# A change to a kernel

A Trainium2 kernel in raw Bass. Each change is traced through the code before it is run; then its result is given, and at the end why.

## The inputs

From the reference program:

~~~python
D_MODEL = 2048
BATCH = 1
SEQ = 256
DEPTH = 1
MIX_WIDTH = D_MODEL
POOL_WIDTH = MIX_WIDTH // 2
POOL_WINDOWS = (2, 4, 8, 16)
POOL_GROUP = POOL_WIDTH // len(POOL_WINDOWS)
ATTN_WIDTH = MIX_WIDTH - POOL_WIDTH
HEAD_DIM = 128
N_HEADS = ATTN_WIDTH // HEAD_DIM
DILATED_PATTERNS = ((128, 1), (512, 4), (2048, 16))
MAX_WINDOW = max(w for w, _ in DILATED_PATTERNS)
Q_BLOCK = 128
IN_WIDTH = POOL_WIDTH + 3 * ATTN_WIDTH
D_FF = 4 * D_MODEL
NORM_EPS = 1e-6
N_BRANCH = 4
BRANCH_WIDTH = 512
EPS = 1e-6
N_MOD = 6
DA_HEADS = 4
DA_QK_DIM = 64
DA_V_DIM = 128
N_BUCKETS = 32
MAX_DISTANCE = 128
ML_HEADS = 4
ML_DIM = 128
ML_CONV = 4
GLA_HEADS = 4
GLA_DK = 64
GLA_DV = 128
GLA_RANK = 16
GLA_TAU = 16.0
CHUNK = 64
S5_CH = 16
S5_GROUPS = BRANCH_WIDTH // S5_CH
S5_STATE = 64
FFN_HIDDEN = -(-(8 * D_MODEL) // (3 * 256)) * 256
DA_QK_W = DA_HEADS * 2 * DA_QK_DIM
DA_V_W = DA_HEADS * DA_V_DIM
ML_W = ML_HEADS * ML_DIM
GLA_K_W = GLA_HEADS * GLA_DK
GLA_V_W = GLA_HEADS * GLA_DV
def setup_inputs(seed=0):
    out = dict(first_inputs(seed))
    for name, value in second_inputs(seed + 1).items():
        if name != "x":
            out[name + "_2"] = value
    return out
def setup_inputs(seed=0):
    import zlib
    import numpy as np
    out = dict(_drawn_inputs(seed))
    spreads = {}
    factors = {'ada_b_2': 3.315,
     'norm_g_2': 7.569,
     'gla_ba_2': 6.012,
     's5_a_re_2': 64.0,
     's5_a_im_2': 64.0,
     's5_log_dt_2': 64.0,
     's5_b_re_2': 64.0,
     's5_b_im_2': 64.0,
     's5_c_re_2': 64.0,
     's5_c_im_2': 64.0,
     's5_glu_b_2': 64.0,
     'b_gate_2': 36.443,
     'rel_bias_2': 7.784}
    for name, (base, spread) in spreads.items():
        noise = np.random.default_rng([zlib.crc32(name.encode()), seed]).standard_normal(out[name].shape)
        drawn = base * np.exp(spread * noise) if base else spread * noise
        out[name] = __import__('jax').numpy.asarray(drawn.astype(out[name].dtype))
    for name, factor in factors.items():
        out[name] = (out[name] * factor).astype(out[name].dtype)
    return out
~~~

## The kernel

This version passes the check below. Parts that the changes do not touch are left out, as marked.

~~~python
from contextlib import ExitStack
import numpy as np
import concourse.bass as bass
from concourse import mybir
F32 = mybir.dt.float32
F32R = mybir.dt.float32r
ALU = mybir.AluOpType
ACT = mybir.ActivationFunctionType
AX_X = mybir.AxisListType.X
P = 128
S = 256
D = 2048
KT = D // P
TT = S // P
EPS = 1e-6
NEG = -1e30
UK = 2
COLS = 512
FT = COLS // P
RAW = 4
LEAD = 4
# ... lines 22 to 24 left out
FFN = 5632
MLP_SUPER = D_FF // COLS
FFN_SUPER = FFN // COLS
R_IN, R_OUT, R_MLP, R_IN2, R_GATE, R_OUT2, R_FFN = 0, 8, 12, 44, 56, 76, 80
H_IN, H_OUT, H_MLP, H_IN2, H_GATE, H_OUT2, H_FFN = 0, 7, 11, 51, 61, 77, 79
def out_evicted(i):
    return H_OUT + i // 2 + 2
OUT_GROUPS = [(0, 0), (1, 0), (0, 1), (1, 1), (2, 0), (2, 1), (3, 0), (3, 1)]
UG = UA // 2
# ... lines 34 to 37 left out
POOL_PAD = max(POOL_WINDOWS)
# ... lines 39 to 41 left out
IN_ORDER = (2, 6, 4, 3, 5, 1, 0, 7)
# ... lines 43 to 60 left out
BR_HEADS = 4
# ... lines 62 to 94 left out
CW = P + S
SMALL_UNITS = 4
SMALL_K = KT // SMALL_UNITS
# ... lines 98 to 114 left out
CONST = {}
# ... lines 116 to 154 left out
    for part, n in enumerate(("s5_b_re_2", "s5_b_im_2")):
# ... lines 156 to 163 left out
    for at, col, n in ((0, COL_GATES, BR_HEADS), (32, COL_GATES + BR_HEADS, BR_HEADS), (64, COL_GLA_A, GLA_RANK)):
# ... lines 165 to 168 left out
    cols = [w[:, in2_col(c):in2_col(c) + COLS].reshape(UA // 2, WIDE_K, P, 2, WIDE_COLS).transpose(3, 0, 2, 1, 4) for c in WIDE]
# ... lines 170 to 172 left out
    cols = [w[:, IN_ORDER[p] * COLS:(IN_ORDER[p] + 1) * COLS].reshape(UA // 2, WIDE_K, P, 2, WIDE_COLS).transpose(3, 0, 2, 1, 4)
            for p in IN_WIDE]
# ... lines 175 to 179 left out
    for qt, (at, keys) in enumerate(((0, P), (P, S))):
# ... lines 181 to 218 left out
def two_blocks(nc, a, consts, columns, x_by_dim, s5_in, s5_blocks, small_in, wide_in1, wide_in2, out):
    ctx = ExitStack()
    def sb(name, shape, dt=F32):
        return ctx.enter_context(nc.sbuf_tensor(name, shape, dt))
    sem = {n: ctx.enter_context(nc.semaphore(n)) for n in SEMS}
    x_in = [ctx.enter_context(nc.semaphore(f"x_in{i}")) for i in range(4)]
    raw_landed = [ctx.enter_context(nc.semaphore(f"raw_landed{i}")) for i in range(RAW)]
    ada_landed = [ctx.enter_context(nc.semaphore(f"ada_landed{i}")) for i in range(ADA_RING)]
    drained = [sem["drained0"], sem["drained1"]]
# ... lines 228 to 232 left out
    hid_hi = sb("hid_hi_part", [P, 2, FT, S], F32R)
    hid_lo = sb("hid_lo_part", [P, 2, FT, S], F32R)
    w_raw = sb("w_raw", [P, RAW, UK, COLS])
# ... lines 236 to 243 left out
    mod_parts = sb("mod_parts", [P, 4, ADA_COLS // QUAD])
    mod_total = sb("mod_total", [QUAD, ADA_COLS // QUAD])
    gains = sb("gains", [P, P])
    gain5, gain6, gain7, gain8 = (gains[:, i * KT:(i + 1) * KT] for i in range(1, 5))
    gain_rows = arena[:, 71, 0:P]
    sums = sb("token_sums", [P, 6, TT, 4])
    tok_var, tok_guess, tok_inv = (sb(n, [P, 8 * TT]) for n in ("tok_var", "tok_guess", "tok_inv"))
    st = sb("st", [P, 2, 16])
    lam = arena[:, 52, :].rearrange("p (a b) -> p a b", a=4)
    lam_prod = arena[:, 53, 0:2 * DA_DIM].rearrange("p (a b) -> p a b", a=2)
    lam_s = sb("lam_s", [P, 8])
    bias_all = sb("bias_table", [P, BR_HEADS])
# ... lines 256 to 261 stand in the diff
    BT = sb("BT", [P, TT, BR_HEADS])
    s5c = [sb(n, [P, 16, S5_CH]) for n in ("s5c_re", "s5c_im")]
    s5pow = [sb(n, [P, 8, 16]) for n in ("s5pow_re", "s5pow_im")]
    s5v = sb("s5v", [P, 16, 16])
    gain_scratch = nc.dram_tensor("gain_scratch", [2, D], F32, kind="Internal")
# ... lines 267 to 272 left out
    def C(name, rows=P, lo=0, n=None):
        at, w = CONST[name]
# ... lines 275 to 278 left out
    def T(t, n=None):
        return arena[:, t, :] if n is None else arena[:, t:t + n, :]
# ... lines 281 to 283 left out
    def held(buf, u):
        return flat(buf[:, u]).rearrange("p (k n) -> p k n", k=UK)
# ... lines 286 to 304 left out
    def span(t, off, n):
        return arena[:, :, :].rearrange("p a b -> p (a b)")[:, t * S + off:t * S + off + n]
    pool_bufs = [span(40, 2 * (POOL_PAD + S) * i, 2 * (POOL_PAD + S)).rearrange("p (a b) -> p a b", a=2) for i in range(2)]
    x_tok = flat(x[:, :, :]).rearrange("p (t d) -> p t d", t=TT)
    def tok(t, n):
        return span(t, 0, TT * n).rearrange("p (t d) -> p t d", t=TT)
    def part(c):
        return slice(c * COLS, (c + 1) * COLS)
# ... lines 313 to 315 left out
    Y_TOK, SCALED_TOK = tok(32, D), tok(0, D)
    MIX_TOK, ACC_TOK, LAST_TOK = tok(0, D), tok(0, D), tok(32, D)
    wide = span(48, 0, D)
# ... lines 319 to 323 left out
    def quad(q):
        return slice(q * QUAD, (q + 1) * QUAD)
    XT = 16
# ... lines 327 to 332 stand in the diff
    SUM_X, SUM_MLP, SUM_MID, SUM_Y, SUM_MIX, SUM_FFN, SUM_POOL, SUM_HEADS = range(8)
    SUM_BRANCH = {1: SUM_POOL, 2: SUM_HEADS}
    def inverse(i, t):
        return tok_inv[:, TT * i + t:TT * i + t + 1]
# ... lines 337 to 349 left out
    def _(sp):
        def load_x(i):
            k0, k1 = X_PIECES[i]
            sp.dma_start(T(XT + k0, k1 - k0), x_by_dim[:, k0:k1]).then_inc(x_in[i], 16)
# ... lines 354 to 356 left out
        def load(R, j, src, cond=True):
            if cond:
                sp.wait_ge(sem["lo_ready"], R * 8 + (j - RAW + 1))
            sp.dma_start(w_raw[:, j % RAW], src).then_inc(raw_landed[j % RAW], 16)
        def load_gate_rows(g):
            sp.wait_ge(sem["gate_bias"], g + 1)
            sp.dma_start(gate_raw, a["b_gate_2"][0][g // 4, part(g % 4)].partition_broadcast(P)).then_inc(sem["gate_rows_in"], 16)
# ... lines 364 to 376 left out
        first = slice(IN_ORDER[0] * COLS, (IN_ORDER[0] + 1) * COLS)
# ... lines 378 to 425 left out
            sp.wait_ge(sem["lo_ready"], in2_before(3, q))
            for k in range(0, SMALL_K, UK):
                sp.dma_start(small(w_raw, q)[:, k:k + UK], small_in[q, :, k:k + UK]).then_inc(raw_landed[q], 16)
        for c, q in IN2_UNITS:
# ... lines 430 to 434 left out
            else:
                col = in2_col(c)
                if (c, q) >= (4, 0):
                    sp.wait_ge(sem["lo_ready"], in2_before(c, q))
# ... lines 439 to 451 left out
        for q in range(2 * UA):
            col = 0 if q < UA else FFN
# ... lines 454 to 464 left out
        R = R_FFN + 2 + 3 * (FFN_SUPER - 3)
        for j in range(6 * UA):
            ada(ADA_LAST, j, G_FFN, ada_cols(G_FFN))
            c, q = FFN_SUPER - 3 + j // (3 * UA), j % (3 * UA)
            if q < 2 * UA:
                col = (c + 1) * COLS + (0 if q < UA else FFN)
                load(R, j, w_ffn_in[q % UA, :, :, col:col + COLS])
            else:
                n, k = (q - 2 * UA) // UB, q % UB
                load(R, j, w_ffn_out[UB * c + k, :, :, n * COLS:(n + 1) * COLS])
# ... lines 475 to 485 stand in the diff
            return nc.tensor.matmul(o, w, r, start=start, stop=stop, skip_group_check=True)
        def unit(R, j, s, hi, lo, k0, first, last, ftiles=FT):
            pe.wait_ge(sem["lo_ready"], R * 8 + (j + 1))
            slot = j % LEAD
            for f in range(ftiles):
                o = SETS[s][f // 2][:, (f % 2) * S:(f % 2 + 1) * S]
                cols = slice(f * P, (f + 1) * P)
                for k in range(UK):
                    mm(o, w_hi[:, slot, k, cols], hi[:, k0 + k], start=first and k == 0 and f % 2 == 0, stop=False)
                    mm(o, w_hi[:, slot, k, cols], lo[:, k0 + k], start=False, stop=False)
                    m = mm(o, w_lo[:, slot, k, cols], hi[:, k0 + k], start=False, stop=last and k == UK - 1)
            m.then_inc(sem["unit_done"], 1)
        def early_unit(j, s, last):
# ... lines 499 to 509 left out
            pe.wait_ge(sem["hi_ready"], R_IN * 8 + (j + 1))
            for k in range(1 if j == 0 else 0, UK):
                high(k)
            pe.wait_ge(sem["lo_ready"], R_IN * 8 + (j + 1))
# ... lines 514 to 519 left out
            pe.wait_ge(sem["lo_ready"], R * 8 + (j + 1))
# ... lines 521 to 528 left out
        def token_half(j, s, t, hi, lo, k0, first, last, keep=0):
# ... lines 530 to 536 left out
        def chunk(R, j0, H, s, hi=hop_hi, lo=hop_lo, nu=UA, ftiles=FT, ready=None, between=None):
# ... lines 538 to 544 left out
        def token_chunk(R, j0, H, s, hi=hop_hi, lo=hop_lo, nu=UA, ready=None, between=None):
# ... lines 546 to 557 left out
                pe.wait_ge(sem["lo_ready"], in2_done(c, q))
# ... lines 559 to 571 left out
                pe.wait_ge(sem["lo_ready"], R_IN * 8 + UA * p + q + 1)
# ... lines 573 to 703 left out
        def down(R, j0, H, s0, par, ready, between=None):
# ... lines 705 to 726 left out
        R, H = R_MLP + 29, H_MLP + 35
# ... lines 728 to 742 left out
        def staggered_chunk(n, R, H, src, between=None):
# ... lines 744 to 749 left out
                        pe.wait_ge(sem["lo_ready"], R * 8 + (q + 1))
# ... lines 751 to 762 left out
        def tiled_down(R, j0, H, hi, lo, before_last=None):
# ... lines 764 to 769 left out
                        pe.wait_ge(sem["lo_ready"], R * 8 + (j0 + q + 1))
# ... lines 771 to 776 left out
                        m.then_inc(sem["half_done"], 1)
# ... lines 778 to 790 left out
            pe.wait_ge(sem["lo_ready"], in2_done(3, q))
# ... lines 792 to 1001 left out
            pe.wait_ge(sem["lo_ready"], R_OUT2 * 8 + (3 * UA + q + 1))
            m = token_half(3 * UA + q, 1, 0, hop_hi, hop_lo, UK * q, False, q == UA - 1)
        m.then_inc(sem["half_done"], 1)
# ... lines 1005 to 1011 left out
        def ffn_step(R, H, at, par, m, between=None):
# ... lines 1013 to 1019 left out
        R, H = R_FFN + 2 + 6 * PAIRS, H_FFN + 1 + 6 * PAIRS
# ... lines 1021 to 1035 left out
    def _(act):
        def copy(o, i, scale=1.0):
            return nc.scalar.activation(o, i, ACT.Copy, scale=scale)
        def split(R, j, first=False, cols=COLS):
# ... lines 1040 to 1042 left out
            copy(w_hi[:, j % LEAD, :, 0:cols], w_raw[:, j % RAW, :, 0:cols]).then_inc(sem["hi_ready"], 1)
        def held_split(R, j):
            act.wait_ge(raw_landed[j % RAW], (R * (8 // RAW) + j // RAW) * 16 + 16)
            copy(held(hid_hi, j), w_raw[:, j % RAW]).then_inc(sem["hi_ready"], 1)
# ... lines 1047 to 1066 left out
            act.wait_ge(sem["tok_var"], k)
            cols = slice(TT * i, TT * (i + n))
            inverse_root(tok_guess[:, cols], tok_var[:, cols]).then_inc(sem["tok_guess"], 1)
        def evict_turned(n, c, banks, scale, bias=None):
# ... lines 1071 to 1080 left out
        def then(ins):
            chained[0] += 1
            ins.then_inc(sem["act_chain"], 1)
            act.wait_ge(sem["act_chain"], chained[0])
        def inverse_root(o, v):
            return nc.scalar.activation(o, v, ACT.Abs_reciprocal_sqrt)
# ... lines 1087 to 1105 left out
                copy(w_hi[:, 0, 1], w_raw[:, 0, 1]).then_inc(sem["hi_ready"], 1)
            else:
                split(R_IN, b, first=b < LEAD)
        def first_mixer(u):
# ... lines 1110 to 1115 left out
                    m.then_inc(sem["tok_sums"], 1)
# ... lines 1117 to 1130 left out
            for h in range(HEADS):
                if u == SCORES_AT[h] + 1:
                    act.wait_ge(sem["a_negmax"], h + 1)
                    e = span(46, CW * (h % 2), CW)
                    for qt, cols in enumerate((slice(0, P), slice(P, CW))):
                        m = nc.scalar.activation(e[:, cols], e[:, cols], ACT.Exp, scale=A_SCALE,
                                                 bias=st[:, h % 2, 2 + qt:3 + qt])
# ... lines 1138 to 1146 left out
            for i, first in enumerate((0, 2)):
                if u == (57, 59)[i]:
                    for g, bank in zip(POOL_ORDER[first:first + 2], ((4, 5), (6, 7))[i]):
                        act.wait_ge(sem["pool_psum"], POOL_ORDER.index(g) + 1)
                        for f in range(2):
                            m = nc.scalar.activation(T(2 * g + f), PS[bank][:, f * S:(f + 1) * S], ACT.Copy,
                                                     scale=vec("pool_scale", 2 * g + f))
# ... lines 1154 to 1220 left out
            copy(hid_hi[:, par], T(HID_T, FT)).then_inc(sem["hid_hi"], 1)
# ... lines 1222 to 1225 left out
            i.then_inc(sem["hid_hi"], 1)
        for j in range(UA):
            split(R_MLP, j + LEAD)
            if j == 0:
                act.wait_ge(drained[1], H_MLP + 1)
                token_square(SUM_MLP, 3, x_tok, 40).then_inc(sem["tok_sums"], 1)
# ... lines 1232 to 1255 left out
        def both_squares():
            act.wait_ge(drained[0], H_IN2)
            act.wait_ge(sem["s_spilled"], 16 * S5_TILES)
            token_square(SUM_MID, 0, x_tok, 16)
            act.wait_ge(sem["half_gained"], 1)
            return token_square(SUM_Y, 0, Y_TOK, 20)
        def half_square(n, t, spare):
# ... lines 1263 to 1276 stand in the diff
            copy(hop_hi[:, 2 * b:2 * b + 2, cols], T(XT + 2 * b, 2)[:, :, cols]).then_inc(sem["hop_hi"], 1)
        def act_rest_pair(n, c, gain, shift):
            act.wait_ge(sem["x_turned"], TURNED[n] + 2 * STAGGER + c - 1)
            act.wait_ge(sem["xT_ready"], KEPT[n] + 2 * STAGGER + 2 * (c - 2))
            for f in range(2):
                k = FT * c + f
                m = nc.scalar.activation(T(XT + k), PS[(4, 6)[c % 2]][:, f * S:(f + 1) * S],
                                         ACT.Identity, scale=gain[:, k:k + 1], bias=mod[:, shift * KT + k:shift * KT + k + 1])
# ... lines 1285 to 1301 left out
        def act_turned_half(n, t, b, gain, shift):
            act.wait_ge(sem["x_turned"], TURNED[n] + STAGGER * t + b + 1)
            act.wait_ge(sem["xT_ready"], KEPT[n] + STAGGER * t + b)
            for k in range(2 * b, 2 * b + 2):
                m = nc.scalar.activation(T(XT + k)[:, t * P:(t + 1) * P], PS[4 + b][:, (k % 2) * P:(k % 2 + 1) * P], ACT.Identity,
                                         scale=gain[:, k:k + 1], bias=mod[:, shift * KT + k:shift * KT + k + 1])
# ... lines 1308 to 1314 left out
        half_square(3, 0, 8).then_inc(sem["tok_sums"], 1)
# ... lines 1316 to 1324 left out
        half_square(3, 1, 28).then_inc(sem["tok_sums"], 1)
# ... lines 1326 to 1332 left out
        def projection_unit(c, q):
            ahead = in2_ahead(c, q)
            slot = ahead[1] % LEAD
            at = UA * ahead[0] + ahead[1] + (UA - LEAD if ahead[0] == 3 else 0)
# ... lines 1337 to 1339 left out
                copy(small(w_hi, slot), small(w_raw, slot)).then_inc(sem["hi_ready"], 2)
            else:
                copy(w_hi[:, slot], w_raw[:, slot]).then_inc(sem["hi_ready"], 1)
# ... lines 1343 to 1371 left out
        for h in range(BR_HEADS):
            c = 4 + h
            for q in range(UA):
                projection_unit(c, q)
                wide_lo(c, q)
                if q in (1, 2):
# ... lines 1378 to 1380 left out
                    for qt, cols in enumerate((slice(0, P), slice(P, CW))):
                        i = nc.scalar.activation(e[:, cols], e[:, cols], ACT.Exp, bias=st[:, 0, 2 * m + qt:2 * m + qt + 1],
                                                 accum_out=st[:, 1, 2 * m + qt:2 * m + qt + 1])
# ... lines 1384 to 1489 left out
        def last_steps(u):
# ... lines 1491 to 1495 left out
            if u == 2:
                act.wait_ge(sem["s_glu_psum"], 1)
                for f in range(4):
                    m = nc.scalar.activation(T(28 + f), PS[4 + f // 2][:, (f % 2) * S:(f % 2 + 1) * S], ACT.Sigmoid,
                                             bias=vec("s5_glu_b_2", f))
                m.then_inc(sem["s_glu"], 1)
        for i in range(4):
            source = (0, 4, 0, 24)[i]
            for j in range(40):
                split(R_GATE + 5 * i, j + LEAD)
                if j == (4 if i == 3 else 0):
# ... lines 1507 to 1509 left out
                    copy(hid_hi[:, 0], T(source, FT)).then_inc(sem["op_hi"], 1)
# ... lines 1511 to 1540 left out
                    copy(hop_hi[:, UK * b:UK * b + UK], T(16 + UK * b, UK)).then_inc(sem["merged_hi"], 1)
        def mix_square(c, t, junk):
# ... lines 1543 to 1551 stand in the diff
                act.wait_ge(sem["merged_turned"], 4)
                for b in range(2):
                    copy(hop_hi[:, 12 + 2 * b:14 + 2 * b], halves(PS[5 + b][:])).then_inc(sem["merged_hi"], 1)
            if j % UA == UA - 1:
                c = j // UA
                for t in range(TT):
                    m = mix_square(c, t, span(24, t * COLS, COLS))
                m.then_inc(sem["mix_read"], 1)
# ... lines 1560 to 1577 stand in the diff
        hi_half(7, 0, 1)
        act_turned_half(7, 0, 2, gain7, 3)
# ... lines 1580 to 1591 stand in the diff
            hi_half(7, 1, b + 1)
        def product_hi(par, m):
            act.wait_ge(sem["hid_turned"], m + MLP_SUPER)
            copy(hid_hi[:, par], T(PROD_T, FT)).then_inc(sem["hid_hi"], 1)
# ... lines 1596 to 1616 left out
        R, m = R_FFN + 2 + 6 * PAIRS, 2 * PAIRS + MLP_SUPER
# ... lines 1618 to 1628 left out
        inverse_root(tok_guess[:, TT * SUM_MID:TT * SUM_MID + 1], tok_var[:, TT * SUM_MID:TT * SUM_MID + 1])
        for j in range(UA - LEAD):
            split(R + 6, j + LEAD)
        for c in range(2):
            act.wait_ge(drained[c], R_END_H)
            token_square(SUM_FFN, c, ACC_TOK, (24, 28)[c])
        def final_square(n, t, spare):
            act.wait_ge(sem["half_added"], 4 + 2 * t + n - 2 + 1)
# ... lines 1637 to 1645 stand in the diff
        steps = [0]
        def then(ins):
            steps[0] += 1
            ins.then_inc(sem["dve_chain"], 1)
            dve.wait_ge(sem["dve_chain"], steps[0])
        def stt(o, i0, scalar, i1, op0, op1, **k):
            return V.scalar_tensor_tensor(o, i0, scalar, i1, op0, op1, **k)
        def split(R, j, cols=COLS):
            dve.wait_ge(sem["hi_ready"], R * 8 + (j + 1))
            V.tensor_tensor(w_lo[:, j % LEAD, :, 0:cols], w_raw[:, j % RAW, :, 0:cols],
                            w_hi[:, j % LEAD, :, 0:cols].bitcast(F32), ALU.subtract).then_inc(sem["lo_ready"], 1)
# ... lines 1657 to 1662 stand in the diff
            dve.wait_ge(sem["unit_done"], R * 8 + (j + 1))
            for t in range(TT):
                m = V.tensor_tensor(at[:, t, part(c)], SETS[s][t][:], at[:, t, part(c)], ALU.add)
            m.then_inc(drained[s], 1)
        def newton(o, v, guess):
# ... lines 1668 to 1673 stand in the diff
            then(V.reduce_sum(v, sums[:, i], axis=AX_X))
            V.tensor_scalar(v, v, 1.0 / D, EPS, ALU.mult, ALU.add).then_inc(sem["tok_var"], 1)
        def token_inverse(k, i, n=1):
            cols = slice(TT * i, TT * (i + n))
            dve.wait_ge(sem["tok_guess"], k)
            then(newton(tok_inv[:, cols], tok_var[:, cols], tok_guess[:, cols]))
        def branch_lo(first, n, name):
            for k in range(first, first + n):
                i = HOP[1] + (k + BRANCH_TILES // 2) % BRANCH_TILES if k < BRANCH_TILES else HOP[2] + k - BRANCH_TILES
                dve.wait_ge(sem["hop_hi"], i + 1)
                stt(hop_lo[:, k], T(k), vec(name, k % BRANCH_TILES), hop_hi[:, k].bitcast(F32),
                    ALU.mult, ALU.subtract).then_inc(sem["hop_ready"], 1)
# ... lines 1686 to 1692 left out
        def add_branch(i):
            c, half = OUT_GROUPS[i]
# ... lines 1695 to 1699 left out
        def lo_pair(n, b):
            dve.wait_ge(sem["hop_hi"], HOP[n] + 2 * (b + 1))
            V.tensor_tensor(hop_lo[:, 2 * b:2 * b + 2], T(XT + 2 * b, 2), hop_hi[:, 2 * b:2 * b + 2].bitcast(F32),
                            ALU.subtract).then_inc(sem["hop_ready"], 2)
# ... lines 1704 to 1706 left out
        V.memset(bias_all[:], 1.0).then_inc(sem["dve_chain"], 1)
        steps[0] += 1
        dve.wait_ge(sem["dve_chain"], 1)
# ... lines 1710 to 1766 left out
        def first_mixer(u):
            for h in range(HEADS):
# ... lines 1769 to 1780 left out
                if u == SCORES_AT[h] + 2:
                    dve.wait_ge(sem["a_exp"], h + 1)
                    for qt, cols in enumerate(QT):
                        m = stt(s[:, cols], s[:, cols], 1.0, C("count")[:, cols], ALU.mult, ALU.mult,
                                accum_out=stat[:, 4 + qt:5 + qt])
# ... lines 1786 to 1790 left out
        def pool_end(g):
            dve.wait_ge(sem["pool_summed"], POOL_ORDER.index(g) + 1)
            u, total = T(2 * g, 2), pool_bufs[POOL_BUFS[g][-1]]
            scale = C("poolfix", lo=g * POOL_PAD, n=POOL_PAD).unsqueeze(1).to_broadcast([P, 2, POOL_PAD])
# ... lines 1795 to 1890 left out
                token_variance(1, SUM_X, sem["tok_sums"], 1)
# ... lines 1892 to 1932 left out
            dve.wait_ge(sem["hid_hi"], m + 1)
# ... lines 1934 to 1948 left out
                token_variance(2, SUM_MLP, sem["tok_sums"], 2)
# ... lines 1950 to 1956 left out
            dve.wait_ge(sem["hid_hi"], m + 1)
# ... lines 1958 to 1992 left out
        def lo_half(n, t, b):
            cols = slice(t * P, (t + 1) * P)
            dve.wait_ge(sem["hop_hi"], HOP[n] + STAGGER * t + b + 1)
            V.tensor_tensor(hop_lo[:, 2 * b:2 * b + 2, cols], T(XT + 2 * b, 2)[:, :, cols],
                            hop_hi[:, 2 * b:2 * b + 2, cols].bitcast(F32), ALU.subtract).then_inc(sem["hop_ready"], 1)
# ... lines 1998 to 2017 left out
        def last_part(n, t):
            k = 2 * t + n - 2
            if t == 0:
                dve.wait_ge(sem["half_done"], n - 1)
            else:
                dve.wait_ge(sem["unit_done"], (R_MLP + 29) * 8 + 20 + UB * (n - 1))
            V.tensor_tensor(x_tok[:, t, part(n)], SETS[n % 2][t][:], x_tok[:, t, part(n)], ALU.add).then_inc(sem["half_added"], 1)
            dve.wait_ge(sem["half_added"], k + 1)
# ... lines 2026 to 2051 stand in the diff
        split(R_IN2, 1)
        lo_half(5, 0, 1)
        last_part(3, 1)
# ... lines 2055 to 2062 stand in the diff
        mid_scaled(0, part(2))
        turned_half(5, 1, 1, gain5, 0)
# ... lines 2065 to 2067 left out
        turned_half(5, 1, 3, gain5, 0)
        lo_half(5, 1, 2)
# ... lines 2070 to 2075 stand in the diff
            dve.wait_ge(sem["hi_ready"], in2_done(*ahead))
            if ahead[0] == 3:
                V.tensor_tensor(small(w_lo, slot), small(w_raw, slot), small(w_hi, slot).bitcast(F32),
                                ALU.subtract).then_inc(sem["lo_ready"], 2)
            else:
                V.tensor_tensor(w_lo[:, slot], w_raw[:, slot], w_hi[:, slot].bitcast(F32), ALU.subtract).then_inc(sem["lo_ready"], 1)
# ... lines 2082 to 2178 left out
        def mlstm_scores(h):
# ... lines 2180 to 2182 left out
            for qt, cols in enumerate(QT):
                m = stt(e[:, cols], PS[5][:, cols], ML_SCALE, e[:, cols], ALU.mult, ALU.mult,
                        accum_out=st[:, 1, 4 + qt:5 + qt])
# ... lines 2186 to 2357 left out
        for i in range(4):
            R, H = R_GATE + 5 * i, H_GATE + 4 * i
            source = (0, 4, 0, 24)[i]
            for j in range(40):
# ... lines 2362 to 2364 left out
                if j == (5 if i == 3 else 1):
                    dve.wait_ge(sem["op_hi"], i + 1)
                    V.tensor_tensor(hid_lo[:, 0], T(source, FT), hid_hi[:, 0].bitcast(F32),
                                    ALU.subtract).then_inc(sem["hid_ready"], 1)
# ... lines 2369 to 2383 left out
                if i == 3 and 0 <= b < 6:
                    dve.wait_ge(sem["merged_hi"], b + 1)
                    V.tensor_tensor(hop_lo[:, UK * b:UK * b + UK], T(16 + UK * b, UK), hop_hi[:, UK * b:UK * b + UK].bitcast(F32),
# ... lines 2387 to 2404 stand in the diff
        for j in range(4 * UA - LEAD):
            split(R_OUT2, j + LEAD)
            if j == 3:
                dve.wait_ge(sem["merged_hi"], UA)
                for b in range(2):
                    V.tensor_tensor(hop_lo[:, 12 + 2 * b:14 + 2 * b], halves(PS[5 + b][:]),
                                    hop_hi[:, 12 + 2 * b:14 + 2 * b].bitcast(F32), ALU.subtract).then_inc(sem["merged_ready"], 1)
# ... lines 2412 to 2416 left out
            if j == 26:
                dve.wait_ge(sem["mod_ready"], G_FFN)
                then(stt(gain7, mod[:, 4 * KT:5 * KT], 1.0, vec("norm_g_2", 2 * KT, KT), ALU.add, ALU.mult))
            if j % UA == UA - 1:
                c = j // UA
                dve.wait_ge(sem["wide_in"], 32)
                dve.wait_ge(sem["mix_read"], c + 1)
                for t in range(TT):
                    m = gained_mix(c, t)
# ... lines 2426 to 2461 stand in the diff
        turned_half(7, 1, 1, gain7, 3)
        lo_half(7, 1, 0)
# ... lines 2464 to 2481 left out
        def product_lo(par, m):
            dve.wait_ge(sem["hid_hi"], m + 1)
            V.tensor_tensor(hid_lo[:, par], T(PROD_T, FT), hid_hi[:, par].bitcast(F32), ALU.subtract).then_inc(sem["hid_ready"], 1)
# ... lines 2485 to 2509 left out
        R, H, m0 = R_FFN + 2 + 6 * PAIRS, H_FFN + 1 + 6 * PAIRS, MLP_SUPER + 2 * PAIRS
        for j in range(48):
# ... lines 2512 to 2523 left out
            down_ends(R, j, 24 * par + 16, 0, ACC_TOK)
# ... lines 2525 to 2533 left out
        R = R + 6
        def final_gain(n, t):
# ... lines 2536 to 2544 stand in the diff
            if j == 2:
                dve.wait_ge(sem["wide_in"], 48)
                final_gains(0)
        def final_part(n, t):
            k = 2 * t + n - 2
            if t == 0:
                dve.wait_ge(sem["half_done"], 3 + n - 1)
            else:
                dve.wait_ge(sem["unit_done"], R * 8 + LEAD + UB * (n - 1))
# ... lines 2554 to 2580 stand in the diff
        steps = [0]
        def then(ins):
            steps[0] += 1
            ins.then_inc(sem["pool_chain"], 1)
            pool.wait_ge(sem["pool_chain"], steps[0])
# ... lines 2586 to 2588 left out
        pool.wait_ge(sem["lo_ready"], 12)
# ... lines 2590 to 2594 left out
        at = 0
# ... lines 2596 to 2639 left out
            pool.wait_ge(sem["lo_ready"], R_MLP * 8 + u + LEAD + 1)
# ... lines 2641 to 2662 left out
        for t in range(S5_TILES):
            first = UA + 6 * UA * t
# ... lines 2665 to 2680 left out
        at = [[383, P], [P * 384, BR_HEADS]]
        bias = span(28, 0, BR_HEADS * CW).rearrange("p (h j) -> p h j", h=BR_HEADS)
# ... lines 2683 to 2725 left out
            outputs_back(t)
        pool.wait_ge(sem["x_parked"], 16)
        pool.wait_ge(sem["merged_ready"], UA)
        pool.dma_start(x[:], x_scratch[:]).then_inc(sem["x_back"], 16)
        pool.dma_start(wide, gain_scratch[0].partition_broadcast(P)).then_inc(sem["wide_in"], 16)
        pool.wait_ge(sem["res_ready"], 4)
        pool.wait_ge(sem["hop_ready"], HOP[7] + KT)
        G.memset(T(0, KT), 0.0).then_inc(sem["cleared"], 1)
        gain_out(1)
        pool.dma_start(wide, gain_scratch[1].partition_broadcast(P)).then_inc(sem["wide_in"], 16)
    ctx.close()
# ... lines 2737 to 2763 left out
~~~

## The check

Each version is built for the chip and then run in the instruction-level simulator with its race detector on. The run must end, and the outputs must be finite and agree with the reference within bounds. A version can fail by a data race, a semaphore race, a deadlock, NaN or inf, wrong values, a read of memory that it has not written, or a refusal by the build. The simulator fills memory that was never written with NaN and refuses most reads of bytes that still belong to an earlier tile. The race detector takes semaphore waits and drains, with what follows from them, as order. Queue order serves between TensorE's matmuls and transposes, except in the row-tile case below; on another engine it does not order a compute instruction's write after an earlier compute instruction's read, whatever the distance. It also counts as data races, when nothing orders them, two engines on one PSUM bank and 32-partition quadrant, reads included; two matmuls from different row tiles of one tiling mode into one bank and quadrant; and two Pool instructions in which different Q7 cores both read or both write the same 16 partitions, the cores being counted from each operand's start partition. A wait on an engine's compute instruction covers its earlier compute instructions. Most reads of SBUF or PSUM bytes last written under another tensor's name are refused, padding included.

## Change 1, to the kernel above

~~~diff
--- before.py
+++ after.py
@@ -256,6 +256,7 @@
     BROWS = slice(64, 64 + N_BUCKETS + 1)
     bias_table = bias_all[BROWS, :]
     gate_b = sb("gate_b", [BR_HEADS, 2])
+    row_junk = sb("row_junk", [P, 16])
     row_store = sb("row_store", [P, 2, S])
     gate_rows = row_store[0:BR_HEADS]
     gla_a, wa2 = (row_store[64:64 + GLA_RANK, i, :] for i in range(2))
@@ -327,6 +328,9 @@
     HALF_D = D // 2
     def half(h):
         return slice(h * HALF_D, (h + 1) * HALF_D)
+    ROW_SCALE = -4.0 / D
+    LONG_SQUARE = HALF_D - S
+    RESULTS = ((0, part(0)), (0, part(1)), (0, half(1)), (1, half(0)), (1, part(2)), (1, part(3)))
     IN2_TILE = (8, 0, 4, None, 12, 16, 20, 24, 28, 32, 36, 40)
     STAGGER = LEAD
     MIX_COL, NEXT_COL = (8, 1), (0, 9)
@@ -475,11 +479,10 @@
         for n in range(4):
             for k in range(UB):
                 load(R_FFN + 3 * FFN_SUPER - 1, UB * n + k, w_ffn_out[UB * (FFN_SUPER - 1) + k, :, :, n * COLS:(n + 1) * COLS])
-        for t in range(TT):
-            for c in range(4):
-                sp.wait_ge(sem["res_ready"], 4 + 4 * t + c + 1)
-                sp.dma_start(out[0, t * P:(t + 1) * P, part(c)], LAST_TOK[:, t, part(c)]).then_inc(sem["stored"], 16)
-        sp.wait_ge(sem["stored"], 16 * 8)
+        for n, (t, cols) in enumerate(RESULTS):
+            sp.wait_ge(sem["res_ready"], 4 + n + 1)
+            sp.dma_start(out[0, t * P:(t + 1) * P, cols], LAST_TOK[:, t, cols]).then_inc(sem["stored"], 16)
+        sp.wait_ge(sem["stored"], 16 * len(RESULTS))
     @block.tensor
     def _(pe):
         def mm(o, w, r, start=True, stop=True):
@@ -1263,14 +1266,21 @@
             k = 2 * t + n - 2
             cols = part(n)
             act.wait_ge(sem["half_added"], k + 1)
-            nc.scalar.activation(span(spare, 0, COLS), x_tok[:, t, cols], ACT.Square, accum_out=sums[:, SUM_MID, t, n:n + 1])
+            m = nc.scalar.activation(span(spare, 0, COLS), x_tok[:, t, cols], ACT.Square, accum_out=sums[:, SUM_MID, t, n:n + 1])
+            if n == 3:
+                m.then_inc(sem["tok_sums"], 1)
             act.wait_ge(sem["half_gained"], 2 + k + 1)
             return nc.scalar.activation(span(spare + 2, 0, COLS), Y_TOK[:, t, cols], ACT.Square,
                                         accum_out=sums[:, SUM_Y, t, n:n + 1])
+        def root_of_last(col, last):
+            nc.scalar.activation(tok_guess[:, col:col + 1], last, ACT.Abs_reciprocal_sqrt, scale=ROW_SCALE,
+                                 bias=tok_var[:, col:col + 1]).then_inc(sem["tok_guess"], 1)
         def pair_guess(k, t):
+            act.wait_ge(sem["tok_sums"], 4 + 2 * t)
             act.wait_ge(sem["tok_var"], k)
-            cols = slice(TT * SUM_MID + t, TT * SUM_Y + t + 1, TT)
-            inverse_root(tok_guess[:, cols], tok_var[:, cols]).then_inc(sem["tok_guess"], 1)
+            root_of_last( TT * SUM_Y + t, sums[:, SUM_Y, t, 3:4])
+            mid = slice(TT * SUM_MID + t, TT * SUM_MID + t + 1)
+            inverse_root(tok_guess[:, mid], tok_var[:, mid]).then_inc(sem["tok_guess"], 1)
         def hi_half(n, t, b):
             cols = slice(t * P, (t + 1) * P)
             act.wait_ge(sem["xT_ready"], KEPT[n] + STAGGER * t + b + 1)
@@ -1543,9 +1553,12 @@
             return nc.scalar.activation(junk, SETS[c % 2][t][:], ACT.Square, accum_out=sums[:, SUM_MIX, t, c:c + 1])
         def row_square(t, h, spare):
             return nc.scalar.activation(span(spare, 0, HALF_D), x_tok[:, t, half(h)], ACT.Square, accum_out=sums[:, SUM_X, t, h:h + 1])
-        def row_guess(k, col, n=1):
+        def row_front(col, first, n, at):
+            nc.scalar.activation(row_junk[:, at:at + n], first, ACT.Copy, scale=ROW_SCALE, bias=-4 * EPS / n,
+                                 accum_out=tok_var[:, col:col + 1]).then_inc(sem["tok_var"], 1)
+        def row_guess(k, col, last):
             act.wait_ge(sem["tok_var"], k)
-            inverse_root(tok_guess[:, col:col + n], tok_var[:, col:col + n]).then_inc(sem["tok_guess"], 1)
+            root_of_last(col, last)
         for j in range(4 * UA - LEAD):
             split(R_OUT2, j + LEAD)
             if j == 2:
@@ -1560,18 +1573,24 @@
         for j in range(HELD[7]):
             held_split(R_FFN, j)
         inverse_root(tok_guess[:, TT * SUM_MID:TT * SUM_MID + 1], tok_var[:, TT * SUM_MID:TT * SUM_MID + 1])
+        act.wait_ge(sem["mix_read"], 3)
+        for t in range(TT):
+            row_front(MIX_COL[t], sums[:, SUM_MIX, t, 0:3], 3, 3 * t)
         act.wait_ge(sem["half_done"], 3)
         mix_square(3, 0, span(67, 0, COLS)).then_inc(sem["mix_read"], 1)
-        row_guess(5, MIX_COL[0])
+        act.wait_ge(sem["mix_read"], 4)
+        row_guess(5, MIX_COL[0], sums[:, SUM_MIX, 0, 3:4])
         act.wait_ge(sem["res_ready"], 1)
-        row_square(0, 0, 59)
+        row_square(0, 0, 59).then_inc(sem["tok_sums"], 1)
         act.wait_ge(sem["res_ready"], 2)
-        nc.scalar.activation(span(64, 0, COLS), x_tok[:, 0, part(2)], ACT.Square,
-                             accum_out=sums[:, SUM_X, 0, 1:2]).then_inc(sem["tok_sums"], 1)
-        row_guess(6, NEXT_COL[0])
+        nc.scalar.activation(span(64, 0, LONG_SQUARE), x_tok[:, 0, HALF_D:HALF_D + LONG_SQUARE], ACT.Square,
+                             accum_out=sums[:, SUM_X, 0, 2:3]).then_inc(sem["tok_sums"], 1)
+        act.wait_ge(sem["tok_sums"], 8)
+        row_guess(7, NEXT_COL[0], sums[:, SUM_X, 0, 2:3])
         act.wait_ge(sem["unit_done"], R_FFN * 8)
         mix_square(3, 1, span(69, 0, COLS)).then_inc(sem["mix_read"], 1)
-        row_guess(7, MIX_COL[1])
+        act.wait_ge(sem["mix_read"], 5)
+        row_guess(6, MIX_COL[1], sums[:, SUM_MIX, 1, 3:4])
         act_turned_half(7, 0, 0, gain7, 3)
         hi_half(7, 0, 0)
         act_turned_half(7, 0, 1, gain7, 3)
@@ -1580,12 +1599,15 @@
         hi_half(7, 0, 2)
         split(R_FFN, 2)
         act.wait_ge(sem["res_ready"], 3)
-        row_square(1, 0, 24)
+        row_square(1, 0, 24).then_inc(sem["tok_sums"], 1)
         hi_half(7, 0, 3)
+        act.wait_ge(sem["tok_sums"], 9)
+        row_front(NEXT_COL[1], sums[:, SUM_X, 1, 0:1], 1, 6)
         act.wait_ge(sem["res_ready"], 4)
         row_square(1, 1, 28).then_inc(sem["tok_sums"], 1)
+        act.wait_ge(sem["tok_sums"], 10)
+        row_guess(8, NEXT_COL[1], sums[:, SUM_X, 1, 1:2])
         split(R_FFN, 3)
-        row_guess(8, NEXT_COL[1])
         for b in (0, 2):
             act_turned_half(7, 1, b, gain7, 3)
             hi_half(7, 1, b)
@@ -1637,9 +1659,12 @@
             return nc.scalar.activation(span(spare, 0, COLS), ACC_TOK[:, t, part(n)], ACT.Square,
                                         accum_out=sums[:, SUM_FFN, t, n:n + 1])
         for t in range(TT):
-            final_square(2, t, 56 + 4 * t)
+            final_square(2, t, 56 + 4 * t).then_inc(sem["tok_sums"], 1)
+            act.wait_ge(sem["tok_sums"], 11 + 2 * t)
+            row_front(TT * SUM_FFN + t, sums[:, SUM_FFN, t, 0:3], 3, 7 + 3 * t)
             final_square(3, t, 58 + 4 * t).then_inc(sem["tok_sums"], 1)
-            row_guess(9 + t, TT * SUM_FFN + t)
+            act.wait_ge(sem["tok_sums"], 12 + 2 * t)
+            row_guess(9 + t, TT * SUM_FFN + t, sums[:, SUM_FFN, t, 3:4])
     @block.vector
     def _(dve):
         V = nc.vector
@@ -1657,6 +1682,10 @@
         def held_split(R, j):
             dve.wait_ge(sem["hi_ready"], R * 8 + (j + 1))
             V.tensor_tensor(held(hid_lo, j), w_raw[:, j % RAW], held(hid_hi, j).bitcast(F32), ALU.subtract).then_inc(sem["lo_ready"], 1)
+        def held_piece(R, j, k):
+            dve.wait_ge(sem["hi_ready"], R * 8 + (j + 1))
+            return V.tensor_tensor(held(hid_lo, j)[:, k, :], w_raw[:, j % RAW, k, :], held(hid_hi, j)[:, k, :].bitcast(F32),
+                                   ALU.subtract)
         def halves(ap):
             return ap.rearrange("p (a b) -> p a b", a=2)
         def add_tokens(R, j, s, at, c):
@@ -1668,6 +1697,13 @@
             then(stt(v, v, -0.5, guess, ALU.mult, ALU.mult))
             then(V.tensor_tensor(v, v, guess, ALU.mult))
             return stt(o, v, 1.5, guess, ALU.add, ALU.mult)
+        def row_var(col, last):
+            then(stt(tok_inv[:, col:col + 1], last, ROW_SCALE, tok_var[:, col:col + 1], ALU.mult, ALU.add))
+        def row_inverse(k, col):
+            var, inv, half_root = (a[:, col:col + 1] for a in (tok_var, tok_inv, tok_guess))
+            dve.wait_ge(sem["tok_guess"], k)
+            then(stt(var, inv, half_root, half_root, ALU.mult, ALU.mult))
+            then(stt(inv, var, 3.0, half_root, ALU.add, ALU.mult))
         def token_variance(k, i, sig, count):
             dve.wait_ge(sig, count)
             v = tok_var[:, TT * i:TT * (i + 1)]
@@ -2026,26 +2062,33 @@
             gained(t, n).then_inc(sem["half_gained"], 1)
             if t == 1:
                 dve.sem_inc(drained[n % 2], 1)
-        def pair_variance(k, t):
+        def pair_front(t):
             mid, both = (tok_var[:, TT * i + t:TT * i + t + 1] for i in (SUM_MID, SUM_Y))
-            dve.wait_ge(sem["tok_sums"], k)
+            dve.wait_ge(sem["tok_sums"], 3 + 2 * t)
             V.reduce_sum(mid, sums[:, SUM_MID, t], axis=AX_X)
-            then(V.reduce_sum(both, sums[:, SUM_Y, t], axis=AX_X))
-            V.tensor_scalar(both, both, 1.0 / D, None, ALU.mult)
+            then(V.reduce_sum(both, sums[:, SUM_Y, t, 0:3], axis=AX_X))
+            V.tensor_scalar(both, both, ROW_SCALE, None, ALU.mult)
             then(V.tensor_scalar(mid, mid, 1.0 / D, EPS, ALU.mult, ALU.add))
-            stt(both, mid, EPS, both, ALU.mult, ALU.add).then_inc(sem["tok_var"], 1)
-        def pair_inverse(k, t):
-            cols = slice(TT * SUM_MID + t, TT * SUM_Y + t + 1, TT)
-            dve.wait_ge(sem["tok_guess"], k)
+            m = stt(both, mid, -4 * EPS, both, ALU.mult, ALU.add)
+            m.then_inc(sem["tok_var"], 1)
+        def pair_inverse(t):
+            dve.wait_ge(sem["tok_var"], 3 + t)
+            dve.wait_ge(sem["tok_sums"], 4 + 2 * t)
+            row_var(TT * SUM_Y + t, sums[:, SUM_Y, t, 3:4])
+            row_inverse(3 + 2 * t, TT * SUM_Y + t)
+        def mid_inverses():
+            cols = slice(TT * SUM_MID, TT * SUM_MID + TT)
+            dve.wait_ge(sem["tok_guess"], 6)
             then(newton(tok_inv[:, cols], tok_var[:, cols], tok_guess[:, cols]))
         def mid_scaled(t, cols):
             return V.tensor_scalar(SCALED_TOK[:, t, cols], Y_TOK[:, t, cols], inverse(SUM_Y, t), None, ALU.mult)
         last_part(2, 0)
         last_part(3, 0)
-        held_split(R_IN2, 0)
-        pair_variance(3, 0)
-        pair_inverse(3, 0)
+        held_piece(R_IN2, 0, 0)
+        pair_front(0)
+        pair_inverse(0)
         mid_scaled(0, half(0)).then_inc(sem["rows_ready"], 1)
+        held_piece(R_IN2, 0, 1).then_inc(sem["lo_ready"], 1)
         last_part(2, 1)
         turned_half(5, 0, 1, gain5, 0)
         lo_half(5, 0, 0)
@@ -2055,8 +2098,8 @@
         split(R_IN2, 2)
         lo_half(5, 0, 2)
         turned_half(5, 0, 3, gain5, 0)
-        pair_variance(4, 1)
-        pair_inverse(4, 1)
+        pair_front(1)
+        pair_inverse(1)
         mid_scaled(1, half(0)).then_inc(sem["rows_ready"], 1)
         lo_half(5, 0, 3)
         split(R_IN2, 3)
@@ -2070,6 +2113,7 @@
         lo_half(5, 1, 3)
         mid_scaled(0, part(3))
         mid_scaled(1, part(3)).then_inc(sem["rows_ready"], 1)
+        mid_inverses()
         def projection_unit(c, q):
             ahead = in2_ahead(c, q)
             slot = ahead[1] % LEAD
@@ -2387,18 +2431,9 @@
                                     ALU.subtract).then_inc(sem["merged_ready"], 1)
         def gained_mix(c, t):
             return V.tensor_tensor(MIX_TOK[:, t, part(c)], SETS[c % 2][t][:], wide[:, part(c)], ALU.mult)
-        def row_variance(col, i, t, n):
-            v = tok_var[:, col:col + 1]
-            then(V.reduce_sum(v, sums[:, i, t, 0:n], axis=AX_X))
-            return V.tensor_scalar(v, v, 1.0 / D, EPS, ALU.mult, ALU.add)
-        def row_inverse(k, col, n=1):
-            dve.wait_ge(sem["tok_guess"], k)
-            cols = slice(col, col + n)
-            then(newton(tok_inv[:, cols], tok_var[:, cols], tok_guess[:, cols]))
-        def add_mix(t, h):
+        def add_mix(t, cols):
             col = MIX_COL[t]
-            stt(x_tok[:, t, half(h)], MIX_TOK[:, t, half(h)], tok_inv[:, col:col + 1], x_tok[:, t, half(h)],
-                ALU.mult, ALU.add).then_inc(sem["res_ready"], 1)
+            return stt(x_tok[:, t, cols], MIX_TOK[:, t, cols], tok_inv[:, col:col + 1], x_tok[:, t, cols], ALU.mult, ALU.add)
         def scaled(t, cols):
             col = NEXT_COL[t]
             return V.tensor_scalar(Y_TOK[:, t, cols], x_tok[:, t, cols], tok_inv[:, col:col + 1], None, ALU.mult)
@@ -2426,36 +2461,46 @@
                 m.then_inc(drained[c % 2], 1)
         for j in range(HELD[7]):
             held_split(R_FFN, j)
+        dve.wait_ge(sem["half_done"], 3)
+        then(gained_mix(3, 0))
+        dve.wait_ge(sem["tok_var"], 5)
+        dve.wait_ge(sem["mix_read"], 4)
+        row_var(MIX_COL[0], sums[:, SUM_MIX, 0, 3:4])
         dve.wait_ge(sem["x_back"], 16)
-        dve.wait_ge(sem["mix_read"], 4)
-        row_variance(MIX_COL[0], SUM_MIX, 0, 4).then_inc(sem["tok_var"], 1)
-        then(gained_mix(3, 0))
-        row_inverse(5, MIX_COL[0])
-        add_mix(0, 0)
-        add_mix(0, 1)
+        row_inverse(7, MIX_COL[0])
+        add_mix(0, half(0)).then_inc(sem["res_ready"], 1)
+        add_mix(0, half(1)).then_inc(sem["res_ready"], 1)
         dve.wait_ge(sem["res_ready"], 2)
-        then(stt(span(66, 0, COLS), x_tok[:, 0, part(3)], 1.0, x_tok[:, 0, part(3)], ALU.mult, ALU.mult,
-                 accum_out=sums[:, SUM_X, 0, 2:3]))
-        dve.wait_ge(sem["tok_sums"], 5)
-        row_variance(NEXT_COL[0], SUM_X, 0, 3).then_inc(sem["tok_var"], 1)
-        row_inverse(6, NEXT_COL[0])
+        own = slice(HALF_D + LONG_SQUARE, D)
+        then(stt(span(63, 0, HALF_D - LONG_SQUARE), x_tok[:, 0, own], 1.0, x_tok[:, 0, own], ALU.mult, ALU.mult,
+                 accum_out=sums[:, SUM_X, 0, 1:2]))
+        dve.wait_ge(sem["tok_sums"], 7)
+        v = tok_var[:, NEXT_COL[0]:NEXT_COL[0] + 1]
+        then(V.reduce_sum(v, sums[:, SUM_X, 0, 0:2], axis=AX_X))
+        V.tensor_scalar(v, v, ROW_SCALE, -4 * EPS, ALU.mult, ALU.add).then_inc(sem["tok_var"], 1)
+        dve.wait_ge(sem["tok_var"], 7)
+        dve.wait_ge(sem["tok_sums"], 8)
+        row_var(NEXT_COL[0], sums[:, SUM_X, 0, 2:3])
+        row_inverse(8, NEXT_COL[0])
         scaled(0, half(0)).then_inc(sem["rows_ready"], 1)
         dve.wait_ge(sem["mix_read"], 5)
-        row_variance(MIX_COL[1], SUM_MIX, 1, 4).then_inc(sem["tok_var"], 1)
+        row_var(MIX_COL[1], sums[:, SUM_MIX, 1, 3:4])
         gained_mix(3, 1).then_inc(drained[1], 1)
-        row_inverse(7, MIX_COL[1])
+        row_inverse(9, MIX_COL[1])
+        dve.wait_ge(drained[1], H_OUT2 + 3)
+        add_mix(1, part(0))
         lo_half(7, 0, 0)
-        dve.wait_ge(drained[1], H_OUT2 + 3)
-        add_mix(1, 0)
+        add_mix(1, part(1)).then_inc(sem["res_ready"], 1)
         lo_half(7, 0, 1)
-        add_mix(1, 1)
+        add_mix(1, half(1)).then_inc(sem["res_ready"], 1)
         lo_half(7, 0, 2)
         turned_half(7, 0, 3, gain7, 3)
         split(R_FFN, 2)
         lo_half(7, 0, 3)
-        dve.wait_ge(sem["tok_sums"], 6)
-        row_variance(NEXT_COL[1], SUM_X, 1, 2).then_inc(sem["tok_var"], 1)
-        row_inverse(8, NEXT_COL[1])
+        dve.wait_ge(sem["tok_var"], 8)
+        dve.wait_ge(sem["tok_sums"], 10)
+        row_var(NEXT_COL[1], sums[:, SUM_X, 1, 1:2])
+        row_inverse(10, NEXT_COL[1])
         scaled(1, half(0)).then_inc(sem["rows_ready"], 1)
         split(R_FFN, 3)
         scaled(0, part(2))
@@ -2536,9 +2581,8 @@
             return V.tensor_tensor(LAST_TOK[:, t, part(n)], ACC_TOK[:, t, part(n)], wide[:, part(n)], ALU.mult)
         def final_gains(n):
             dve.wait_ge(drained[n], R_END_H)
-            for t in range(TT):
-                m = final_gain(n, t)
-            then(m)
+            gain = wide[:, part(n)].rearrange("p (a c) -> p a c", a=1).to_broadcast([P, TT, COLS])
+            then(V.tensor_tensor(LAST_TOK[:, :, part(n)], ACC_TOK[:, :, part(n)], gain, ALU.mult))
         for j in range(UA - LEAD):
             down_ends(R, j, 0, 0, ACC_TOK)
             split(R, j + LEAD)
@@ -2554,27 +2598,26 @@
             V.tensor_tensor(ACC_TOK[:, t, part(n)], SETS[n % 2][t][:], ACC_TOK[:, t, part(n)], ALU.add).then_inc(sem["half_added"], 1)
             dve.wait_ge(sem["half_added"], 4 + k + 1)
             then(final_gain(n, t))
-        def result(t, c):
-            stt(LAST_TOK[:, t, part(c)], LAST_TOK[:, t, part(c)], inverse(SUM_FFN, t), x_tok[:, t, part(c)],
+        def result(t, cols):
+            stt(LAST_TOK[:, t, cols], LAST_TOK[:, t, cols], inverse(SUM_FFN, t), x_tok[:, t, cols],
                 ALU.mult, ALU.add).then_inc(sem["res_ready"], 1)
-        cols = [TT * SUM_FFN + t for t in range(TT)]
+        def final_inverse(t):
+            col = TT * SUM_FFN + t
+            dve.wait_ge(sem["tok_var"], 9 + t)
+            dve.wait_ge(sem["tok_sums"], 12 + 2 * t)
+            row_var(col, sums[:, SUM_FFN, t, 3:4])
+            row_inverse(11 + t, col)
         final_part(2, 0)
         final_gains(1)
         final_part(3, 0)
-        dve.wait_ge(sem["tok_sums"], 7)
-        row_variance(cols[0], SUM_FFN, 0, 4).then_inc(sem["tok_var"], 1)
-        row_inverse(9, cols[0])
+        final_inverse(0)
         final_part(2, 1)
-        result(0, 0)
-        result(0, 1)
+        result(*RESULTS[0])
+        result(*RESULTS[1])
         final_part(3, 1)
-        dve.wait_ge(sem["tok_sums"], 8)
-        row_variance(cols[1], SUM_FFN, 1, 4).then_inc(sem["tok_var"], 1)
-        result(0, 2)
-        row_inverse(10, cols[1])
-        result(0, 3)
-        for c in range(4):
-            result(1, c)
+        final_inverse(1)
+        for t, cols in RESULTS[2:]:
+            result(t, cols)
     @block.gpsimd
     def _(pool):
         G = nc.gpsimd
~~~

### Trace

1. The hunks in order.
- `row_junk` [P,16]: new SBUF tensor.
- Constants `ROW_SCALE` = -4/2048, `LONG_SQUARE` = 768, six `RESULTS`.
- SP: six stores, `res_ready` 5..10, `stored` 96.
- ACT `half_square`: extra `tok_sums` increment at n == 3. New `root_of_last`. `pair_guess` raises `tok_guess` twice.
- ACT `row_front` (Copy with `accum_out` into `tok_var`) and a new `row_guess`.
- ACT mix section: fronts, new self-waits, a 768-column square.
- ACT t = 1 rows: front of column 9, `tok_sums` 9 and 10.
- ACT final loop: fronts of columns 10 and 11.
- DVE `held_piece`, `row_var`, new `row_inverse`.
- DVE `pair_front`, `pair_inverse`, `mid_inverses` (three hunks); the held split cut in two.
- DVE `row_variance` removed; `add_mix` takes columns.
- DVE mix section reordered: `gained_mix(3, 0)` moves to the front; waits renumbered.
- DVE `final_gains` as one broadcast op; `final_inverse`; results by `RESULTS`.

2. Arithmetic. Let v be mean square + EPS. Three elements, each `ROW_SCALE`·s − 4·EPS/3, add to `ROW_SCALE`·Σ − 4·EPS. With the last term the argument is −4v, and `Abs_reciprocal_sqrt` gives h = 1/(2√v). `row_var` leaves −4v in `tok_inv`. `row_inverse` forms −4v·h², then (3 − 4v·h²)·h, the Newton step for the guess 2h. In `pair_front`, −4·EPS·mid plus `ROW_SCALE`·Σ is −4 times the old expression. The values agree.

3. `tok_sums`. The old `pair_variance(3, 0)` puts two increments before this section. `half_square(3, 0)` gives 3 and 4, `half_square(3, 1)` gives 5 and 6. Then 7 (row 0 half 0), 8 (long square), 9, 10, and 11..14 in the final loop. The waits `3 + 2 * t`, `4 + 2 * t`, 7..10, `11 + 2 * t`, `12 + 2 * t` each name the right producer. All increments come from ACT.

4. `tok_var` now has two producers: can different increments meet one wait? The sequence is 3, 4 DVE; 5, 6 ACT fronts; 7 DVE; 8, 9, 10 ACT. The call sites of `pair_guess` are left out; its `act.wait_ge(sem["tok_var"], k)` with the old values 3 and 4 puts the fronts after increment 4. DVE's 7 follows `dve.wait_ge(sem["mix_read"], 4)`, whose producer stands behind both fronts on ACT, so that wait covers them. ACT's 8 follows `row_guess(7, ...)`. The sequence is fixed.

5. `tok_guess`. The values are 3, 4 for t = 0 and 5, 6 for t = 1. `row_inverse(3 + 2 * t, ...)` waits 3 and 5, and `mid_inverses` waits 6. Then 7 is column 8, 8 is column 0, 9 is column 1, 10 is column 9, and 11, 12 are columns 10, 11. DVE's numbers match. `row_inverse` overwrites `tok_var[col]`, which ACT reads as bias; `dve.wait_ge(sem["tok_guess"], k)` orders that write after the read.

6. `row_front` operands. It reads SBUF `sums`, takes an immediate scale and bias, and accumulates into SBUF. The Trainium skill, "ScalarE activation tables: per-element evaluation and per-set limits", states that immediates and the accumulator output work alike whichever table is read. The junk columns are 0-2, 3-5, 6, 7-9 and 10-12: disjoint, inside 16, never read. With UA = 8 (16 k-tiles, UK = 2) the loop runs j = 0..27 and raises `mix_read` at 7, 15, 23. So `act.wait_ge(sem["mix_read"], 3)` covers `sums[:, SUM_MIX, t, 0:3]`.

7. `held_piece`. Piece 0 carries no increment; piece 1 raises `lo_ready`, and a wait on it covers piece 0. No printed `lo_ready` increment lies between the two, so the numbering holds. The ACT lines right after `half_square(3, 0, 8)`, the `pair_guess` call among them, are left out; no cycle shows in the printed ones.

8. `mid_inverses` now writes `tok_inv[:, 4:6]` later than before. The readers of those columns are left out, so nothing is concluded here.

9. The moved `gained_mix(3, 0)`. It reads `SETS[c % 2][t][:]` = `SETS[1][0]`. `SETS` holds matmul outputs (`o = SETS[s][f // 2]` in `unit`), so this is PSUM: 512 fp32 columns, one bank, all 128 partitions. ACT's `mix_square(3, 0, span(67, 0, COLS))` reads the same `SETS[1][0][:]`. Is one read ordered before the other?
- Old DVE order: `dve.wait_ge(sem["mix_read"], 4)`, then `gained_mix(3, 0)`. Increment 4 is on that `mix_square`, so DVE read after ACT.
- New DVE order: `dve.wait_ge(sem["half_done"], 3)`, `then(gained_mix(3, 0))`, and only afterwards `tok_var` 5 and `mix_read` 4.
- DVE's earlier waits: `mix_read` up to 3 in the loop, and `hi_ready` in `held_split`. Those increments are on ACT instructions ahead of `mix_square(3, 0)`.
- ACT's waits before its read: `raw_landed`, `mix_read` 3, `half_done` 3. `gained_mix(3, 0)` raises only `dve_chain`. ACT next waits on a later DVE instruction at `res_ready` 1, after its read.

Both engines are released by the same increment, `half_done` 3, with no order either way. The Trainium skill, "PSUM — Partial Sum Buffer", states that a ScalarE read and a VectorE read of one bank and quadrant collide, and the check counts this as a data race. The order is missing on every schedule.

10. The rest of the mix section.
- `gained_mix(3, 1)` still follows `mix_read` 5, so `SETS[1][1]` is ordered.
- `add_mix(1, part(0))` follows `drained[1]` at `H_OUT2 + 3`, and `res_ready` 3 on `add_mix(1, part(1))` covers it. The total stays 4.
- Junk tiles: 59-62, 63, 64-66, 67-68, 69-70, all disjoint.
- Row 0 columns: 0-1023 ACT, 1024-1791 ACT, 1792-2047 DVE, all 2048 counted.
- DVE's reduce of `sums[..., 0:2]` follows its own `then` and `tok_sums` 7.
- Cycle test: ACT's `row_guess(7)` needs DVE's `tok_var` 7, which needs only `tok_sums` 7, already issued.

11. The tail. `final_gains` reads a [P, 2, 512] broadcast of `wide`, all operands in SBUF from partition 0. `final_inverse(0)` needs `tok_sums` 12, hence `half_added` 6 from `final_part(3, 0)`, which stands before it. `final_inverse(1)` needs 14, hence `half_added` 8 from `final_part(3, 1)`, also before it. `RESULTS` covers each row block once, and increments 5..10 match SP's order. `stored` 96 is six DMAs of 16.

12. Weighing. The counts, the arithmetic and the tail close. Steps 7 and 8 rest on lines left out and carry no finding. The one fault the printed lines show is step 9, and it is certain: ACT and DVE read PSUM bank `SETS[1][0]` with no wait between them. The forecast is that the race detector reports this bank conflict as a data race.

Verdict before the run: it fails with a data race (chance of passing: 4 in 100).

### Result

The version failed with a data race.

~~~text
PsumBankConflict: PSUM bank conflict (core 0): Activation READ(ps2) and the earlier DVE READ(ps2) both use PSUM bank 2, partitions 0-31, and nothing orders them: the earlier instruction is DVE instruction #1894 and engine Activation is only synchronized with DVE instructions through #1891.
Prior Instruction I-16853 : DVE TensorTensor wait:S[half_done]>=3 out=[dt.float32@arena_set+1536:[[18432, 128], [1, 512]]] in=[dt.float32@ps2_set:[[512, 128], [1, 512]], dt.float32@arena_set+13824:[[18432, 128], [1, 512]]] op=AluOpType.mult  update:S[dve_chain]++1
Current Instruction I-13216 : ACT Activation wait:S[half_done]>=3 out=[dt.float32@arena_set+17152:[[18432, 128], [1, 512]], dt.float32@token_sums_set+35:[[48, 128], [1, 1]]] in=[dt.float32@ps2_set:[[512, 128], [1, 512]], 0, 1, 0] func=ActivationFunctionType.Square  update:S[mix_read]++1
~~~

## Trying a fix

Step 9 found this fault. PSUM bank 2, `ps2`, is `SETS[1][0]`: DVE #1894 is `gained_mix(3, 0)`, and the Activation Square is `mix_square(3, 0, ...)`, which raises `mix_read` to 4. Both wait for `half_done` 3. The repair must put DVE's `mix_read` 4 wait before its read.

~~~diff
--- before.py
+++ after.py
@@ -2463,7 +2463,7 @@
             held_split(R_FFN, j)
         dve.wait_ge(sem["half_done"], 3)
+        dve.wait_ge(sem["mix_read"], 4)
         then(gained_mix(3, 0))
         dve.wait_ge(sem["tok_var"], 5)
-        dve.wait_ge(sem["mix_read"], 4)
         row_var(MIX_COL[0], sums[:, SUM_MIX, 0, 3:4])
         dve.wait_ge(sem["x_back"], 16)
~~~

The fourth `mix_read` increment sits on the ACT square, so DVE's read now follows ACT's. ACT needs no later DVE step to reach that square, so no cycle arises. No count changes, and `gained_mix(3, 1)` already follows `mix_read` 5. The product still stands before the row statistics and the `x_back` wait. The main risk is a second fault hidden behind this one, in the later accumulator columns, junk tiles or tail. Chance of passing: 84 in 100.

The patched version passed the check.

The pass confirms that the `mix_read` 4 wait cures the fault; the patched version was not run on a chip. It gives up only the multiply's early start. The `half_done` 3 wait above it is now redundant and adds no order. "The repair must put DVE's `mix_read` 4 wait before its read" is too strong: a ScalarE wait for the product, ahead of `mix_square(3, 0, ...)`, would also order the pair. No other printed place needs mending.

## Why change 1 failed

Two engines may not access one PSUM bank and quadrant unordered, reads included; the check applies this rule. Before the change, `dve.wait_ge(sem["mix_read"], 4)` stood above `gained_mix(3, 0)` and protected it.

On a chip, reads that overlap would raise `PSUM_COLLISION`, status 1004, and mostly return wrong data, by the Trainium skill, "PSUM — Partial Sum Buffer". Overlap is likely, as one increment releases both.

The trace in hindsight. Step 9 decided it, and it holds.

Steps 4, 7 and 8 rested on left-out lines: the call sites of `pair_guess`, the ScalarE lines before it, and the readers of `tok_inv[:, 4:6]`. Step 6 inferred UA = 8, which is not printed. The patched version keeps `held_piece`, `pair_guess`, `mid_inverses` and the 768-column split of step 10 as the change wrote them, and it passed, so none of them hid a second fault that the check finds. No run tested any of these hunks alone.

To carry over. When a VectorE or ScalarE read of PSUM moves above a wait, check whether that wait was the one ordering it against the other engine's read of the same bank and quadrant. A shared wait on the matmul's semaphore orders both reads after the matmul, not one after the other.
